# A change to a kernel

A Trainium2 kernel in Tile. Each change is traced through the code before it is run; then its result is given, and at the end why.

## The inputs

From the reference program:

~~~python
D_MODEL = 1024
BATCH = 1
SEQ = 2048
DEPTH = 1
CTX_LEN = 256
GRID_W = 64
EPS = 1e-6
NEG_INF = -1e30
GDN_HEADS = 4
GDN_DK = 128
GDN_DV = 128
GDN_QKV = GDN_HEADS * (2 * GDN_DK + GDN_DV)
GDN_WIDTH = GDN_HEADS * GDN_DV
SHORT_CONV = 5
CHUNK = 64
ATT_HEADS = 8
ATT_KV_HEADS = 2
ATT_GROUP = ATT_HEADS // ATT_KV_HEADS
ATT_HD = 64
ATT_WIDTH = ATT_HEADS * ATT_HD
ATT_KV_WIDTH = ATT_KV_HEADS * ATT_HD
WINDOW = 128
ATT_BLOCK = 128
ROPE_BASE = 10000.0
AXIS_DIM = ATT_HD // 2
STATE_SIZES = (GDN_QKV, 2 * GDN_HEADS, 2 * GDN_HEADS, ATT_KV_WIDTH, ATT_KV_WIDTH)
REST_SIZES = (GDN_WIDTH, ATT_WIDTH, ATT_WIDTH, D_MODEL, D_MODEL)
N_STATE = GDN_QKV + 4 * GDN_HEADS + 2 * ATT_KV_WIDTH
N_IN = N_STATE + GDN_WIDTH + 2 * ATT_WIDTH + 2 * D_MODEL
kernel_name = 'hybrid_gdn_swa_prefix_dit'
_drawn_inputs = setup_inputs
def setup_inputs(seed: int = 0) -> dict:
    key = jax.random.key(seed)
    ks = jax.random.split(key, 18)
    f32 = jnp.float32
    def nrm(k, shape, s):
        return jax.random.normal(k, shape, f32) * s
    x = nrm(ks[0], (BATCH, SEQ, D_MODEL), 1.0)
    c = nrm(ks[1], (BATCH, D_MODEL), 1.0)
    ctx = nrm(ks[2], (BATCH, CTX_LEN, D_MODEL), 1.0)
    c_ctx = nrm(ks[3], (D_MODEL,), 1.0)
    norm_w = 1.0 + nrm(ks[4], (DEPTH, D_MODEL), 0.02)
    w_mod = nrm(ks[5], (DEPTH, D_MODEL, 3 * D_MODEL), 0.5 * D_MODEL ** -0.5)
    b_mod = nrm(ks[6], (DEPTH, 3 * D_MODEL), 0.01)
    w_in = nrm(ks[7], (DEPTH, D_MODEL, N_IN), D_MODEL ** -0.5)
    conv_w = nrm(ks[8], (DEPTH, SHORT_CONV, GDN_QKV), SHORT_CONV ** -0.5)
    a_log = jnp.log(jax.random.uniform(ks[9], (DEPTH, 2, GDN_HEADS), f32, 1.0, 16.0))
    dt = jnp.exp(jax.random.uniform(ks[10], (DEPTH, 2, GDN_HEADS), f32, math.log(1e-3), math.log(1e-1)))
    dt_bias = dt + jnp.log(-jnp.expm1(-dt))
    gdn_norm_w = 1.0 + nrm(ks[11], (DEPTH, GDN_DV), 0.02)
    q_norm_w = 1.0 + nrm(ks[12], (DEPTH, ATT_HD), 0.02)
    k_norm_w = 1.0 + nrm(ks[13], (DEPTH, ATT_HD), 0.02)
    sink = nrm(ks[14], (DEPTH, ATT_HEADS), 0.5)
    w_proj_a = nrm(ks[15], (DEPTH, GDN_WIDTH, D_MODEL), GDN_WIDTH ** -0.5)
    w_proj_b = nrm(ks[16], (DEPTH, ATT_WIDTH, D_MODEL), ATT_WIDTH ** -0.5)
    w_out = nrm(ks[17], (DEPTH, D_MODEL, D_MODEL), D_MODEL ** -0.5)
    return {'x': x, 'c': c, 'ctx': ctx, 'c_ctx': c_ctx, 'norm_w': norm_w, 'w_mod': w_mod,
            'b_mod': b_mod, 'w_in': w_in, 'conv_w': conv_w, 'a_log': a_log, 'dt_bias': dt_bias,
            'gdn_norm_w': gdn_norm_w, 'q_norm_w': q_norm_w, 'k_norm_w': k_norm_w, 'sink': sink,
            'w_proj_a': w_proj_a, 'w_proj_b': w_proj_b, 'w_out': w_out}
def setup_inputs(seed=0):
    import zlib
    import numpy as np
    out = dict(_drawn_inputs(seed))
    spreads = {}
    factors = {'ctx': 7.737,
     'c_ctx': 3.769,
     'norm_w': 8.0,
     'b_mod': 8.0,
     'a_log': 3.843,
     'gdn_norm_w': 8.0,
     'q_norm_w': 8.0,
     'k_norm_w': 8.0,
     'sink': 8.0}
    for name, (base, spread) in spreads.items():
        noise = np.random.default_rng([zlib.crc32(name.encode()), seed]).standard_normal(out[name].shape)
        drawn = base * np.exp(spread * noise) if base else spread * noise
        out[name] = jnp.asarray(drawn.astype(out[name].dtype))
    for name, factor in factors.items():
        out[name] = (out[name] * factor).astype(out[name].dtype)
    return out
~~~

## The kernel

This version passes the check below. Parts that the changes do not touch are left out, as marked.

~~~python
from contextlib import ExitStack, nullcontext
import numpy as np
import concourse.bass as bass
import concourse.tile as tile
from concourse import mybir
F32 = mybir.dt.float32
F32R = mybir.dt.float32r
BF16 = mybir.dt.bfloat16
AF = mybir.ActivationFunctionType
ALU = mybir.AluOpType
AX = mybir.AxisListType
PSUM = bass.MemoryType.PSUM
DRAM = bass.MemoryType.DRAM
L, LC, D = 2048, 256, 1024
KT = D // 128
NB, NCB = L // 128, LC // 128
NC = NB + NCB
H = 4
EPS = 1e-6
C_ST, C_QB = 1536, 2320
C_ZA, C_ZB, C_GA, C_GB = 1808, 2832, 3344, 4368
NST = 272
VB, SB, KB = 1, 1, 1
def f32(ap):
    return ap.bitcast(F32)
def hybrid(tc, ins, out, dbg=None, upto=9):
    nc = tc.nc
    V, S, G, T = nc.vector, nc.scalar, nc.gpsimd, nc.tensor
    ctx = ExitStack()
    with ctx:
        _hybrid(ctx, tc, nc, V, S, G, T, ins, out, dbg, upto)
def _hybrid(ctx, tc, nc, V, S, G, T, ins, out, dbg, upto):
    dma = nc.sync.dma_start
    adma = nc.scalar.dma_start
    dram = ctx.enter_context(tc.tile_pool(name="dram", bufs=1, space=DRAM))
    cst = ctx.enter_context(tc.tile_pool(name="cst", bufs=1))
    pers = ctx.enter_context(tc.tile_pool(name="pers", bufs=1))
    def dscr(name, shape, dt=F32):
        return dram.tile(shape, dt, name=name)
    def mem(tag):
        if dbg is not None:
            print("MEM", tag, tile.free_sbuf_bytes_per_partition(tc))
    def dump(name, t):
        if dbg is not None and name in dbg:
            dma(dbg[name], t)
    ident = cst.tile([128, 128], F32, name="ident")
    dma(ident, ins["k_mats"][0])
    identr = cst.tile([128, 128], F32R, name="identr")
    V.tensor_copy(identr, ident)
    w_in = ins["w_in"][0]
    expo = cst.tile([128, 2], F32, name="expo")
    V.memset(expo[:, 0:1], -0.5)
    V.memset(expo[:, 1:2], 0.5)
    def rsq(o, x, j=0):
        G.tensor_tensor(o, x, expo[:, j:j + 1].to_broadcast(list(x.shape)), op=ALU.pow)
    modA = pers.tile([128, KT, 2], F32, name="modA")
    modB = pers.tile([128, KT, 2], F32, name="modB")
    silc = pers.tile([128, KT, 2], F32, name="silc")
    bg = pers.tile([128, NC, 16], F32, name="bg")
    al = pers.tile([128, 8], F32, name="al")
    dtb = pers.tile([128, 8], F32, name="dtb")
    rstd = pers.tile([128, NC], F32, name="rstd")
    beta = pers.tile([128, NC, 8], F32, name="beta")
    g = pers.tile([128, NC, 8], F32, name="g")
    ghi = pers.tile([128, NC, 8], F32R, name="ghi")
    glo = pers.tile([128, NC, 8], F32R, name="glo")
# ... lines 67 to 88 left out
    ysp = many("ysp", 4, [128, KT, 512])
# ... lines 90 to 92 left out
    def hpool(name, groups):
        p = tc.tile_pool(name=name, bufs=1, side="right", reuse_waits="tile")
        hpools.append(p)
        p_ = p.__enter__()
        for gi in groups:
            n = LC if gi == 4 else 512
            hh[gi] = p_.tile([128, KT, n], F32R, name=f"hh{gi}", tag=f"hh{gi}")
            hl[gi] = p_.tile([128, KT, n], F32R, name=f"hl{gi}", tag=f"hl{gi}")
        return p_
# ... lines 102 to 105 left out
    def psum_phase(side, **banks):
        if pst[side]:
            pst[side][0].__exit__(None, None, None)
            pst[side] = None
        if banks:
            pst["n"] += 1
            pool = tc.tile_pool(name=f"ps{pst['n']}", bufs=1, space=PSUM, side=side, reuse_waits="tile")
            pst[side] = (pool, pool.__enter__(), banks)
            for tag, n in banks.items():
                pst[side][1].tile([128, 1024 if tag == "sc" else 512], F32, name=f"{tag}_", tag=tag, bufs=n)
    def psum(tag, shape, dt=F32, name=None):
        _, p, banks = pst["left" if tag in pst["left"][2] else "right"]
        return p.tile(shape, dt, name=name or tag, tag=tag, bufs=banks[tag])
    def acc(shape, dt=F32, name="acc"):
        return psum("acc", shape, dt, name)
    psum_phase("left", acc=3)
    psum_phase("right", hps=4, kt=1)
    def hsrc(c):
        if c < NCB:
            return hh[4][:, :, c * 128:c * 128 + 128], hl[4][:, :, c * 128:c * 128 + 128]
        b = c - NCB
        o = (b % 4) * 128
        return hh[b // 4][:, :, o:o + 128], hl[b // 4][:, :, o:o + 128]
    def scalars1():
# ... lines 130 to 133 left out
        V.tensor_scalar(beta, beta, 1.0, None, op0=ALU.add)
        V.reciprocal(beta, beta)
        buf = py.tile([128, 516], F32, name="spb", tag="y", bufs=4)
# ... lines 137 to 140 left out
        V.tensor_scalar(d, e, 2.0, None, op0=ALU.add)
        V.reciprocal(d, d)
        V.tensor_tensor(e, e, d, op=ALU.mult)
        V.tensor_tensor(d, e, e, op=ALU.mult)
        p = py.tile([128, 512], F32, name="spp", tag="cacc")[:, 0:144].rearrange("p (c n) -> p c n", n=8)
# ... lines 146 to 149 left out
        V.tensor_tensor(p, p, e, op=ALU.mult)
        V.tensor_scalar(xx, xx, 0.0, None, op0=ALU.max)
        V.scalar_tensor_tensor(p, p, 2.0, xx, op0=ALU.mult, op1=ALU.add)
        V.tensor_tensor(g, p, al.unsqueeze(1).to_broadcast(sh), op=ALU.mult)
        V.tensor_copy(ghi, g)
        V.tensor_tensor(glo, g, f32(ghi), op=ALU.subtract)
    def decays(pool, matr, c, le, ge):
        dps = psum("gps", [128, H, 128], name="dps")
        n = 0
        for d, m in ((0, le), (1, ge)):
            for gx in (ghi, glo):
                gm = (pool.tile([128, H, 128], F32R, name="gm", bufs=2) if n < 2 else pb.tile([128, H, 128], F32R, name="gm", tag="dtl", bufs=1) if n == 2 else pb.tile([128, H, 128], F32R, name="gm", tag="st"))
# ... lines 162 to 169 left out
        dt = pb.tile([128, H, 128], F32, name="dt", tag="o")
        S.activation(dt, dps, AF.Exp)
        adma(Dsp[c], dt)
    def mod_gate(pool, ones):
        for n in range(2):
            cs_ = slice(2 * D + n * 512, 2 * D + n * 512 + 512)
            gacc = pool.tile([128, 512], F32, name="gacc", bufs=1)
            for k in range(KT):
                wm = pool.tile([128, 512], F32, name="wmg", bufs=2)
# ... lines 179 to 186 left out
            grow = ev.tile([1, 512], F32, name="grow", tag="rt")
# ... lines 188 to 192 left out
    def weights(src, kt, by_act=False):
        wh = wq.tile([128, KT, 128], F32R, name="wh")
        wl = wq.tile([128, KT, 128], F32R, name="wl")
        for k in range(0, kt, 4):
            wr = wq.tile([128, 4, 128], F32, name="wr", bufs=2)
            dma(wr, src[k * 128:(k + 4) * 128].rearrange("(k p) c -> p k c", p=128))
            if by_act:
                S.copy(wh[:, k:k + 4], wr)
            else:
                G.tensor_scalar(wh[:, k:k + 4], wr, 1.0, 1.0, op0=ALU.mult, op1=ALU.mult)
            V.tensor_tensor(wl[:, k:k + 4], wr, f32(wh[:, k:k + 4]), op=ALU.subtract)
        return wh, wl
    ORDER = [8, 9, 10, 11, 4, 5, 6, 7]
    if True:
        px_ = tc.tile_pool(name="p0x", bufs=4, reuse_waits="tile")
        px = px_.__enter__()
        pm_ = tc.tile_pool(name="p0m", bufs=1, side="right", reuse_waits="tile")
        pm = pm_.__enter__()
        rows = pm.tile([40, 128], F32, name="rows")
# ... lines 212 to 216 left out
        craw = pm.tile([128, 40], F32, name="craw")
# ... lines 218 to 220 left out
        ct = pm.tile([128, KT, 2], F32, name="ct")
        S.activation(ct, cc_, AF.Tanh, scale=0.5)
        V.scalar_tensor_tensor(ct, ct, 1.0, cc_, op0=ALU.add, op1=ALU.mult)
        V.tensor_scalar(silc, ct, 0.5, None, op0=ALU.mult)
        sil4 = pm.tile([128, KT, 4], F32R, name="sil4")
        V.tensor_copy(sil4[:, :, 0:2], silc)
        V.tensor_tensor(sil4[:, :, 2:4], silc, f32(sil4[:, :, 0:2]), op=ALU.subtract)
        sel = pm.tile([4, 2], F32, name="sel")
        V.tensor_tensor(sel, ident[0:4, 0:2], ident[0:4, 2:4], op=ALU.add)
        def load_x(c):
            xt = px.tile([128, D], F32, name="xt")
            src = ins["ctx"][0, c * 128:(c + 1) * 128] if c < NCB else ins["x"][0, (c - NCB) * 128:(c - NCB + 1) * 128]
            dma(xt, src)
            return xt
        def norm_x(c, xt):
            ss = px.tile([128, 2], F32, name="ss")
            for j in range(2):
                junk = px.tile([128, 512], BF16, name="junk", bufs=1)
# ... lines 239 to 241 left out
                else:
                    junk2 = px.tile([128, 512], BF16, name="junk2", bufs=1)
# ... lines 244 to 248 left out
        modT = pm.tile([128, 16, 2], F32, name="modT")
        for j in range(2):
            mps = [psum("acc" if n == 0 else "hps", [4, 512], name=f"mps{n}") for n in range(2)]
            for k in range(KT):
                wm = pm.tile([128, D], F32, name="wm", bufs=7)
                wm_dma = dma(wm, ins["w_mod"][0, k * 128:(k + 1) * 128, j * D:j * D + D])
                wmh = pm.tile([128, D], F32R, name="wmh", bufs=2)
                wml = pm.tile([128, D], F32R, name="wml", bufs=2)
# ... lines 257 to 266 left out
            mrow = pm.tile([4, D], F32, name="mrow", tag="wm", bufs=7)
# ... lines 268 to 278 left out
        def make_h(xts, hi, lo, cc):
            n = len(xts) * 128
            for k in range(0, KT, 2):
                h32 = px.tile([128, 2, 256], F32, name="h32", bufs=2)
                for i in range(2):
                    ps = psum("hps", [128, 512])
                    for j, xt in enumerate(xts):
                        T.transpose(ps[:, j * 128:(j + 1) * 128], xt[:, (k + i) * 128:(k + i + 1) * 128], ident)
                    S.activation(h32[:, i, :n], ps[:, :n], AF.Identity, scale=modA[:, k + i, cc:cc + 1],
                                 bias=modB[:, k + i, cc:cc + 1])
                G.tensor_scalar(hi[:, k:k + 2], h32[:, :, :n], 1.0, 1.0, op0=ALU.mult, op1=ALU.mult)
                V.tensor_tensor(lo[:, k:k + 2], h32[:, :, :n], f32(hi[:, k:k + 2]), op=ALU.subtract)
# ... lines 291 to 293 left out
        pa_ = tc.tile_pool(name="p1a", bufs=2, side="right", reuse_waits="tile")
        pa = pa_.__enter__()
        pw_ = tc.tile_pool(name="p1w", bufs=1, side="right", reuse_waits="tile")
        pw = pw_.__enter__()
        make_h(pre, hh[4], hl[4], 1)
        def tm_weights(col, n):
            wh = pw.tile([128, KT, NST], F32R, name="wh", tag="wh")
            wl = pw.tile([128, KT, NST], F32R, name="wl", tag="wl")
            for k in range(KT):
                wr = pw.tile([128, NST], F32, name="wr", tag="wr", bufs=3)
                dma(wr[:, :n], w_in[k * 128:(k + 1) * 128, col:col + n])
                S.copy(wh[:, k, :n], wr[:, :n])
                V.tensor_tensor(wl[:, k, :n], wr[:, :n], f32(wh[:, k, :n]), op=ALU.subtract)
            return wh[:, :, :n], wl[:, :, :n]
        def tm_dense(c, wh, wl, n):
            ps = acc([128, 512], name="tmps")
            xh, xl = hsrc(c)
            for k in range(KT):
                T.matmul(ps[:, :n], lhsT=xh[:, k], rhs=wh[:, k], start=k == 0, stop=False)
                T.matmul(ps[:, :n], lhsT=xl[:, k], rhs=wh[:, k], start=False, stop=False)
                T.matmul(ps[:, :n], lhsT=xh[:, k], rhs=wl[:, k], start=False, stop=k == KT - 1)
            return ps[:, :n]
# ... lines 316 to 320 left out
        def norm_w(pool, nm):
            wn = pool.tile([128, 2, 64], F32, name="wn", bufs=1)
            with tc.issue_after(wm_dma.ins):
                dma(wn[:, 0], ins[nm].to_broadcast([128, 64]))
            x, y = (wn[:, j].rearrange("p (a h f) -> p a h f", a=2, h=2) for j in range(2))
            G.tensor_copy(y[:, :, 0], x[:, :, 1])
            G.tensor_copy(y[:, :, 1], x[:, :, 0])
            return wn
        wn = norm_w(pa, "k_norm_w")
        def qk_norm_rope(pool, bufs, ps, nh, c, wn):
            ps = ps.rearrange("p (h d) -> p h d", d=64)
            sq = pool.tile([128, 4, 64], F32, name="sq", tag="sq", bufs=bufs)
            S.activation(sq[:, :nh], ps, AF.Square)
            ss = pool.tile([128, 4], F32, name="ssn", bufs=bufs)
# ... lines 335 to 337 left out
            xn = pool.tile([128, 4, 64], F32, name="xn", bufs=bufs)[:, :nh]
# ... lines 339 to 343 left out
            cw = pool.tile([128, 2, 64], F32, name="cw", bufs=bufs)
# ... lines 345 to 347 left out
            t2 = pool.tile([128, 4, 64], F32, name="t2", tag="sq", bufs=bufs)[:, :nh]
# ... lines 349 to 356 left out
        def state_pair(c, pss):
            vst = pa.tile([128, 2, 2, 2, 64], F32R, name="vst", bufs=VB)
            sq = pa.tile([128, 4, 64], F32, name="sq", bufs=SB)
# ... lines 360 to 366 left out
            ss = pa.tile([128, 4], F32, name="ssn")
# ... lines 368 to 370 left out
            xn = pa.tile([128, 4, 64], F32, name="xn", bufs=SB)
# ... lines 372 to 377 left out
            else:
                cw = pa.tile([128, 2, 2, 64], F32, name="cw")
# ... lines 380 to 382 left out
                t2 = pa.tile([128, 4, 64], F32, name="t2", tag="sq", bufs=SB)
# ... lines 384 to 392 left out
            kh = pa.tile([128, 4, 2, 2, 64], F32R, name="kh", bufs=KB)
# ... lines 394 to 396 left out
            ks = pa.tile([128, 2, 2, 2, 128], F32, name="ks", bufs=KB)
# ... lines 398 to 405 left out
        def q_block(pool, c, hv, ps, wn):
            y = qk_norm_rope(pool, 2, ps, 4, c, wn)
            qh = pb.tile([128, 4, 2, 64], F32R, name="qh", tag="st")
            S.copy(qh[:, :, 0], y)
            V.tensor_tensor(qh[:, :, 1], y, f32(qh[:, :, 0]), op=ALU.subtract)
            kt = psum("zt", [128, 4, 128], F32R)
            for h in range(4):
                T.transpose(kt[:, h], qh[:, h].rearrange("p x d -> p (x d)"), identr)
            qs = pb.tile([128, 4, 128], F32, name="qs", tag="o")
            S.copy(qs, f32(kt))
            adma(Qsp[c - NCB, :, hv * 4:hv * 4 + 4], qs)
        mem("p1a")
        state_pair(0, [tm_dense(c, wh, wl, NST) for c in range(NCB)])
        for gi in range(8):
# ... lines 420 to 427 left out
            if gi == 7:
                px_.__exit__(None, None, None)
                wq_ = tc.tile_pool(name="wts", bufs=2, reuse_waits="tile")
# ... lines 431 to 437 left out
    pers2_ = tc.tile_pool(name="pers2", bufs=1)
    pers2 = pers2_.__enter__()
    mats = pers2.tile([128, 5, 128], F32, name="mats")
    dma(mats, ins["k_mats"][1:6].rearrange("m p c -> p m c"))
    le, ge, gt, lt, ones = (mats[:, j] for j in range(5))
    br = pers2.tile([128, NC, 8], F32, name="br")
    brs = pers2.tile([128, NC, 8], F32, name="brs")
    npre = pers2.tile([128, NC, 8], F32, name="npre")
    suf = pers2.tile([128, NC, 8], F32, name="suf")
    tot = pers2.tile([128, NC, 8], F32, name="tot")
    ssk = pers2.tile([128, NC, H], F32, name="ssk")
    rk2 = pers2.tile([128, NC, H], F32, name="rk2")
    rin = pers2.tile([128, NC, H], F32, name="rin")
    alpha = pers2.tile([128, NB, H], F32, name="alpha")
    cw = pers2.tile([128, 12, 5], F32, name="cw")
    def fm_dense(ps, w, xh, xl, kt=KT):
        wh, wl = w
        for k in range(kt):
            T.matmul(ps, lhsT=wh[:, k], rhs=xh[:, k], start=k == 0, stop=False)
            T.matmul(ps, lhsT=wh[:, k], rhs=xl[:, k], start=False, stop=False)
            T.matmul(ps, lhsT=wl[:, k], rhs=xh[:, k], start=False, stop=k == kt - 1)
    def scalars2(pool):
# ... lines 460 to 468 left out
        V.tensor_tensor(brs, br, suf, op=ALU.mult)
        for j in range(2):
            ps = psum("zt", [72, 128])
            T.transpose(ps, br[:, j * 9:j * 9 + 9].rearrange("p c d -> p (c d)"), ident)
            bt = pool.tile([72, 128], F32, name="bt", tag="st")
# ... lines 474 to 476 left out
    ev_ = tc.tile_pool(name="ev", bufs=2, reuse_waits="tile")
    ev = ev_.__enter__()
    py_ = tc.tile_pool(name="p1y", bufs=2, reuse_waits="tile")
    py = py_.__enter__()
    pb_ = tc.tile_pool(name="p1b", bufs=2, reuse_waits="tile")
# ... lines 482 to 485 left out
    def conv(y, m, n):
        a = py.tile([128, 512], F32, name="cacc")[:, :n]
        S.activation(a, y[:, 0:n], AF.Copy, scale=cw[:, m, 0:1])
        for t in range(1, 5):
            V.scalar_tensor_tensor(a, y[:, t:t + n], cw[:, m, t:t + 1], a, op0=ALU.mult, op1=ALU.add)
        S.activation(y[:, 0:n], a, AF.Tanh, scale=0.5)
        last_conv[0] = V.scalar_tensor_tensor(a, y[:, 0:n], 1.0, a, op0=ALU.add, op1=ALU.mult)
        return a
    def decay_of(h, c0, nn):
        dt = pb.tile([128, 4, 128], F32, name="dtl", bufs=1)[:, :nn]
        dma(dt, Dsp[c0:c0 + nn, :, h].rearrange("c p i -> p c i"))
        return dt
    def spill_blocks(d, t, c0, nn, h):
        for b in range(2):
            r = slice(b * 64, b * 64 + 64)
            dma(Nsp[d][c0:c0 + nn, h, b].rearrange("c r i -> r c i"), t[r, :, r])
        dma(offsp[d][c0:c0 + nn, :, h].rearrange("c r i -> r c i"), t[64:128, :, 0:64])
    def finish(m, z, c0, n):
# ... lines 504 to 508 left out
        if m < 4:
            dma(qTsp[h, :, b0 * 128:b0 * 128 + n], z)
            kT = pb.tile([128, 4, 128], F32, name="kTl", tag="st")
# ... lines 512 to 514 left out
        ps = psum("zt", [128, 4, 128])
        for j in range(nn):
            T.transpose(ps[:, j], zc[j], ident)
        if m < 8:
            dt = decay_of(h, c0, nn)
            for j in range(nn):
                junk = pb.tile([128, 128], BF16, name="junk", bufs=1)
# ... lines 522 to 526 left out
            p = pb.tile([128, 4, 128], F32, name="p", tag="o")[:, :nn]
# ... lines 528 to 532 left out
        if m >= 4:
            st = pb.tile([128, 4, 128], F32, name="st")[:, :nn]
            S.copy(st, ps[:, :nn])
            spill((ksp if m < 8 else vsp)[c0:c0 + nn, :, h], st)
        if 4 <= m < 8:
# ... lines 538 to 540 left out
            pt = pb.tile([128, 4, 128], F32, name="pt", tag="o")[:, :nn]
            S.copy(pt, pps[:, :nn])
            spill_blocks(0, pt, c0, nn, h)
    def qkv(order, after, w=None, beside=()):
        w = w or weights(w_in[:, order[0] * 128:order[0] * 128 + 128], KT)
        beside = iter(beside)
        for mi, m in enumerate(order):
# ... lines 548 to 550 left out
            for si, (xh, xl, c0, n) in enumerate(segs):
                ps = acc([128, 512], name="lps")[:, :n]
                fm_dense(ps, w, xh, xl)
                y = py.tile([128, 516], F32, name="y", bufs=4)
# ... lines 555 to 587 left out
    dc_ = tc.tile_pool(name="decay", bufs=1, side="right", reuse_waits="tile")
    dc = dc_.__enter__()
    def all_decays():
        matr = ev.tile([128, 4, 128], F32R, name="matr", tag="rt")[:, 0:2]
        V.tensor_copy(matr, mats[:, 2:4])
        scalars1()
        for c in range(NC):
            decays(dc, matr, c, le, ge)
            yield
# ... lines 597 to 601 left out
    def q_pass(pool):
        wn = norm_w(pool, "q_norm_w")
        for hv in range(2):
            wh = pool.tile([128, KT, 256], F32R, name="qwh", bufs=1)
            wl = pool.tile([128, KT, 256], F32R, name="qwl", bufs=1)
            col = C_QB + hv * 256
            for k in range(0, KT, 2):
                wr = wq.tile([128, 2, 256], F32, name="wrq", tag="wr")
# ... lines 610 to 616 left out
    with tc.tile_pool(name="q_pass", bufs=2, side="right", reuse_waits="tile") as pq:
        jobs = q_pass(pq)
        qkv([0, 1, 2, 3], None, None, jobs)
        for _ in jobs:
            pass
    bs_ = tc.tile_pool(name="base", bufs=1, side="right", reuse_waits="tile")
    bs = bs_.__enter__()
    def runs(chunks):
        out = []
        for i, c in enumerate(chunks):
            if out and c == out[-1][1] + out[-1][2]:
                out[-1][2] += 1
            else:
                out.append([i, c, 1])
        return out
    def base(si, npool, pool, fr, bk):
        n = 8 * len(fr)
        h1 = max(32, n)
        N = npool.tile([128, 64, 64], F32, name="N")
        nb = npool.tile([128, 64], F32, name="nb")
# ... lines 637 to 644 left out
        for q in range(4):
# ... lines 646 to 648 left out
            V.tensor_tensor(N[h1:h1 + n, r, 0:w], N[h1:h1 + n, r, 0:w],
                            nb[h1:h1 + n, r].unsqueeze(2).to_broadcast([n, 16, w]), op=ALU.mult)
        yield 9
        A = N[0:h1 + n]
        for m in range(1, 63):
            tmp = pool.tile([128, 1376], F32, name="btmp")
# ... lines 655 to 658 left out
            V.tensor_tensor(A[:, m + 1:, 0:m], A[:, m + 1:, 0:m], tv, op=ALU.add)
            yield 2 * (65 + 1.04 * r * m) / 1e3
        for q in range(4):
            r, w = slice(q * 16, q * 16 + 16), 64 - q * 16
# ... lines 663 to 665 left out
        for d, chunks in ((0, fr), (1, bk)):
            p0 = d * h1
            dma(Xset[d][si].rearrange("c h b r j -> (c h b) (r j)"), N[p0:p0 + n].rearrange("p r j -> p (r j)"))
            for ci, c in enumerate(chunks):
                Xsp[d][c] = Xset[d][si][ci]
        yield 1
    def base4(fr, bk):
        N = bs2.tile([128, 64, 64], F32, name="N")
        nb = bs2.tile([128, 64], F32, name="nb")
        buf = bs2.tile([128, 1376], F32, name="btmp")
        X = buf[:, 0:1024].rearrange("p (r s) -> p r s", s=16)
# ... lines 677 to 684 left out
        for q in range(4):
            G.memset(X[q * 32:q * 32 + 32].rearrange("p r s -> p (r s)")[:, 16 * q:16 * q + 976:65], 1.0)
        yield
        for q in range(4):
            r, w = slice(q * 16, q * 16 + 16), q * 16 + 16
            V.tensor_tensor(N[0:32, r, 0:w], N[0:32, r, 0:w], nc_[:, 0:w].unsqueeze(1).to_broadcast([32, 16, w]), op=ALU.mult)
            V.tensor_tensor(N[0:32, r, 0:w], N[0:32, r, 0:w], nb[0:32, r].unsqueeze(2).to_broadcast([32, 16, w]), op=ALU.mult)
        for q in range(1, 4):
            dma(N[q * 32:q * 32 + 32], N[0:32])
        yield
        for m in range(63):
            r, n = 63 - m, m // 4 + 1
# ... lines 697 to 700 left out
            if m % 6 == 5:
                yield
        for d, chunks in ((0, fr), (1, bk)):
            for ci, c in enumerate(chunks):
                for q in range(4):
                    p0 = q * 32 + d * 16 + ci * 8
                    dma(X4sp[d, ci, q], X[p0:p0 + 8])
        yield
    def rest(ev, m, by_act):
        col, dst, mm = ((C_ZA, zasp, m) if m < 4 else (C_ZB, zbsp, m - 4) if m < 8 else
                        (C_GA, gasp, m - 8) if m < 16 else (C_GB, gbsp, m - 16))
        w = weights(w_in[:, col + mm * 128:col + mm * 128 + 128], KT, by_act)
        return w, dst, mm
    def rest_run(ev, job, m, gi):
        w, dst, mm = job
        ps = acc([128, 512], name="rps")
        fm_dense(ps, w, hh[gi], hl[gi])
        t = ev.tile([128, 512], F32, name="rt", bufs=2)
        S.activation(t, ps, AF.Tanh, scale=0.5)
        if m < 8:
            V.scalar_tensor_tensor(t, t, 1.0, ps, op0=ALU.add, op1=ALU.mult)
        (dma if m < 8 else adma)(dst[gi][mm], t)
    BESIDE = 15
    PACE = -1
    NWO = 5
    LAT = lambda *cs: [NCB + c for c in cs]
# ... lines 727 to 730 left out
    def gates(ms, gis, beside=(), by_act=False):
        beside = iter(beside)
        job = rest(ev, ms[0], by_act)
        for i, m in enumerate(ms):
            for j, gi in enumerate(gis):
                rest_run(ev, job, m, gi)
                if j == 0:
                    nxt = rest(ev, ms[i + 1], by_act) if i + 1 < len(ms) else None
                    next(beside, None)
            job = nxt
    bs2_ = tc.tile_pool(name="base2", bufs=1, reuse_waits="tile")
    bs2 = bs2_.__enter__()
    with tc.tile_pool(name="gate", bufs=1, reuse_waits="tile") as gp:
        gates(list(range(24)), (2, 3), mod_gate(gp, ones), by_act=True)
    LAST = (LAT(14, 15), LAT(0, 1))
# ... lines 746 to 750 left out
    last_base = base4(*LAST)
    next(last_base)
    mem("r1a")
    bs_.__exit__(None, None, None)
# ... lines 755 to 757 left out
    def paced(i):
        return tc.issue_after(units_done[i]) if 0 <= i < len(units_done) else nullcontext()
    def att_consts(pool):
        kc = pool.tile([128, 2, 2, LC], F32R, name="kc")
        for h in range(2):
            dma(f32(kc[:, h]), Ksp[h, :, :, 0:LC].rearrange("x p t -> p x t"))
        vc = pool.tile([128, NCB, 2, 128], F32R, name="vc")
        dma(f32(vc), Vsp[0:NCB].rearrange("c p h x -> p c h x"))
        band = pool.tile([128, 9, 128], F32, name="band", bufs=1)
# ... lines 767 to 770 left out
        sk = pool.tile([128, 2, 8], F32, name="sk")
# ... lines 772 to 774 left out
    def attention(pool, big, blocks, cc):
        kc, vc, sk, band = cc
        def queries(n):
            lo_b, hi_b = max(n - 1, 0), min(n + 1, NB - 1)
            nw_ = hi_b - lo_b + 1
            W = nw_ * 128
            t0 = (NCB + lo_b) * 128
            qT = pool.tile([128, 8, 128], F32R, name="qT")
            dma(f32(qT), Qsp[n])
            kw = big.tile([128, 2, 2, 384], F32R, name="kw")
            for h in range(2):
                dma(f32(kw[:, h, :, :W]), Ksp[h, :, :, t0:t0 + W].rearrange("x p t -> p x t"))
            vw = pool.tile([128, 3, 2, 128], F32R, name="vw", bufs=2)
            dma(f32(vw[:, :nw_]), Vsp[NCB + lo_b:NCB + hi_b + 1].rearrange("c p h x -> p c h x"))
            return kw, vw, qT, nw_
        def scores(n, kv, qq):
            kw, vw, qT, nw_ = qq
            W = nw_ * 128
            p = big.tile([128, 4, 640], F32, name="pr", bufs=3)
            sm = pool.tile([128, 4, 4], F32, name="sm", bufs=3)
# ... lines 795 to 808 left out
            es = pool.tile([128, 4], F32, name="es")
# ... lines 810 to 817 left out
        def weighted(n, kv, qq, p):
            kw, vw, qT, nw_ = qq
            szb = pool.tile([64, 4, 128], F32, name="szb", bufs=1)
# ... lines 821 to 825 left out
            for kb in range(nk):
# ... lines 827 to 829 left out
                ph = big.tile([128, 4, 128], F32R, name="ph")
                S.copy(ph, pt)
                pl = pool.tile([128, 4, 128], F32R, name="pl")
# ... lines 833 to 835 left out
                last = T.matmul(av, lhsT=v, rhs=pl, start=False, stop=kb == nk - 1)
            units_done.append(last.ins)
            t = pool.tile([64, 4, 128], F32, name="avt", bufs=1)
            S.copy(t, av[64:128])
# ... lines 840 to 844 left out
        def start(i):
            n, kv = units[i]
            if n not in qs:
                qs[n] = queries(n)
            pr[i] = scores(n, kv, qs[n])
        AHEAD = 2
# ... lines 851 to 856 left out
    def in_step(products):
        first = None
        for h in range(H):
            for p in products:
                with tc.issue_after(first.ins) if first else nullcontext():
                    i = p(h)
                first = i
    def merge(pool, cs):
        hs = range(H)
        Xs, offs, tp = [], [], []
        for d, c in enumerate(cs):
            X = pool.tile([128, H, 128], F32, name=f"mx{d}", bufs=2)
            G.memset(X, 0.0)
            if c in LAST[d]:
                x4 = pool.tile([128, 4, H, 16], F32, name="x4")
# ... lines 872 to 880 left out
            off = pool.tile([128, H, 64], F32, name=f"moff{d}", bufs=2)
            dma(off[64:128], offsp[d][c])
            Xs.append(X)
            offs.append(off)
        for d in range(2):
            tps = psum(f"mg{d}", [128, H, 128], name="mtp")
            for h in hs:
                if d == 0:
                    T.transpose(tps[:, h], Xs[0][:, h], ident)
                else:
                    T.transpose(tps[:, h, 64:128], Xs[1][64:128, h], ident[64:128, 64:128])
            tp.append(tps)
        brb = [br[:, c, d * 4:d * 4 + 4].unsqueeze(2).to_broadcast([128, H, 64]) for d, c in enumerate(cs)]
        y0, y1 = offs[0], pool.tile([128, H, 64], F32, name="my1")
        W, X = pool.tile([128, H, 128], F32, name="mw", bufs=2), Xs[1]
# ... lines 896 to 912 left out
    def scan_consts(pool):
        gw = pool.tile([128, 1], F32, name="gw")
        dma(gw, ins["gdn_norm_w"][0].rearrange("(p o) -> p o", o=1))
        V.tensor_scalar(gw, gw, 0.5, None, op0=ALU.mult)
        al2 = pool.tile([128, NB, H], F32, name="al2")
        V.tensor_tensor(al2, alpha, alpha, op=ALU.mult)
        V.tensor_scalar(al2, al2, 1.0 / 128, None, op0=ALU.mult)
        return gw, al2
    def finalize(pool, b, o, cs, d):
        gw, al2 = cs
        ss = pool.tile([128, H], F32, name="fss", bufs=2)
        for h in range(H):
            junk = pool.tile([128, 128], BF16, name="fjunk")
# ... lines 926 to 930 left out
        V.tensor_tensor(o, o, ss.unsqueeze(2).to_broadcast([128, H, 128]), op=ALU.mult)
        sza = pool.tile([128, H, 128], F32, name="sza", bufs=2)
        dma(sza, zasp[b // 4][:, :, b % 4 * 128:b % 4 * 128 + 128].rearrange("h p t -> p h t"))
        def rest():
            ps = psum(f"mg{1 - d}", [128, H, 128], name="fps")
            for h in range(H):
                T.transpose(ps[:, h], o[:, h], ident)
            V.scalar_tensor_tensor(sza, ps, gw, sza, op0=ALU.mult, op1=ALU.mult)
            dma(yasp[b // 4][:, :, b % 4 * 128:b % 4 * 128 + 128].rearrange("h p t -> p h t"), sza)
        return rest
    def scan(pool, pool2, cs, after):
        state = [None, None]
        orders = ([0, 1] + LAT(*range(NB)), [1, 0] + LAT(*range(NB - 1, -1, -1)))
        seen = set()
        late = []
        last_S = [None]
        def bc(t, d, c):
            return t[:, c, d * 4:d * 4 + 4].unsqueeze(2).to_broadcast([128, H, 128])
        def chain(d, st, W):
            c = orders[d][st]
            last = st == NC - 1
            k4 = pool.tile([128, H, 128], F32, name=f"k4{d}", bufs=2)
            if not last:
                dma(k4, ksp[c])
            x = pool.tile([128, H, 128], F32, name=f"x{d}", bufs=2)
# ... lines 956 to 958 left out
            if S0 is not None:
                kT4 = pool.tile([128, H, 128], F32, name=f"kT{d}")
# ... lines 961 to 970 left out
            if not last:
                v3 = pool.tile([128, H, 128], F32, name=f"v3{d}")
                V.tensor_tensor(v3, vps, bc(brs, d, c), op=ALU.mult)
            v2 = None
            if c >= NCB:
                v2 = pool.tile([128, H, 128], F32, name=f"v2{d}", bufs=2)
                for h in range(H):
                    S.activation(v2[:, h], vps[:, h], AF.Copy, scale=br[:, c, d * 4 + h:d * 4 + h + 1])
            if not last:
# ... lines 980 to 982 left out
                S1 = pool.tile([128, H, 128], F32, name=f"S{d}", bufs=2)
# ... lines 984 to 992 left out
        def output(d, st, S0, v2):
            c = orders[d][st]
            b = c - NCB
            qT4 = pool2.tile([128, H, 128], F32, name=f"qT{d}", bufs=2)
            dma(qT4, qTsp[:, :, b * 128:(b + 1) * 128].rearrange("h p t -> p h t"))
            qd = pool2.tile([128, H, 128], F32, name=f"qd{d}", bufs=2)
# ... lines 999 to 1005 left out
            oa = pool2.tile([128, H, 128], F32, name=f"oa{d}", bufs=2)
# ... lines 1007 to 1017 left out
            if b in seen:
                late.append((b, oa, d))
            else:
                dma(osp[b], oa.rearrange("p h d -> p (h d)"))
                seen.add(b)
        W = merge(pool, [orders[d][0] for d in range(2)])
        for st in range(NC):
            r = [chain(d, st, W[d]) for d in range(2)]
            ready = [finalize(pool2, b, oa, cs, d) for b, oa, d in late]
            late.clear()
            if st + 1 < NC:
                W = merge(pool, [orders[d][st + 1] for d in range(2)])
# ... lines 1030 to 1034 left out
            if 2 <= st < NC - 2:
                with tc.high_priority(-after), tc.issue_after(last_S[0].ins):
                    next(last_base, None)
        for b, oa, d in late:
            finalize(pool2, b, oa, cs, d)()
    with tc.tile_pool(name="scan", bufs=1, side="right", reuse_waits="tile") as scp:
        scl_ = tc.tile_pool(name="scan2", bufs=1, reuse_waits="tile")
        scl = scl_.__enter__()
        cs = scan_consts(scl)
        gates(list(range(4)), (1, 0))
        first = tc.cur_priority
        with tc.high_priority(first):
            scan(scp, scl, cs, first)
        gates(list(range(4, BESIDE)), (1, 0))
        mem("r1b")
        scl_.__exit__(None, None, None)
    bs2_.__exit__(None, None, None)
    def proj_w():
        wp.extend([hA.tile([128, 4, D], F32R, name=f"wp{x}", tag=f"h{x}{a}") for x in "hl"] for a in range(2))
        for j in range(2):
            cs_ = slice(j * 512, j * 512 + 512)
            for a, nm in enumerate(("w_proj_a", "w_proj_b")):
                wh, wl = wp[a]
                for k in range(4):
                    wr = wq.tile([128, 512], F32, name="wpr", tag="wr", bufs=2)
                    dma(wr, ins[nm][0, k * 128:k * 128 + 128, cs_])
                    S.copy(wh[:, k, cs_], wr)
                    G.tensor_tensor(wl[:, k, cs_], wr, f32(wh[:, k, cs_]), op=ALU.subtract)
            yield
    def load_y(pool, gi):
        yy = []
        for src, po, tags in ((yasp, wq, ("wh", "wl")), (ybsp, pool, ("ybh", "ybl"))):
            hs, ls = [], []
            for k in range(4):
                if k % 2 == 0:
                    yh = po.tile([128, 2, 512], F32R, name="yh", tag=tags[0])
                    yl = po.tile([128, 2, 512], F32R, name="yl", tag=tags[1])
                yr = wq.tile([128, 512], F32, name="yr", tag="wr", bufs=2)
                dma(yr, src[gi][k])
                last["yh", k] = S.copy(yh[:, k % 2], yr)
                last["yl", k] = V.tensor_tensor(yl[:, k % 2], yr, f32(yh[:, k % 2]), op=ALU.subtract)
                hs.append(yh[:, k % 2])
                ls.append(yl[:, k % 2])
            yy.append((hs, ls))
        return yy
    def project(pool, wp, gi, yy=None, first=-99):
        yy = yy or load_y(pool, gi)
        for m in range(KT):
            i = first + m
            us = []
            ms = slice(m * 128, m * 128 + 128)
            for j, tsp in enumerate((gasp, gbsp)):
                ps = acc([128, 512], name="pps")
                (wh, wl), (hs, ls) = wp[j], yy[j]
                with paced(i):
                    for k in range(4):
                        T.matmul(ps, lhsT=wh[:, k, ms], rhs=hs[k], start=k == 0, stop=False)
                        T.matmul(ps, lhsT=wh[:, k, ms], rhs=ls[k], start=False, stop=False)
                        T.matmul(ps, lhsT=wl[:, k, ms], rhs=hs[k], start=False, stop=k == 3)
                if j == 0:
                    t = ev.tile([128, 512], F32, name="ta", tag="rt", bufs=2)
                else:
                    t = pool.tile([128, 512], F32, name="tb")
                dma(t, tsp[gi][m])
                V.scalar_tensor_tensor(t, t, 1.0, ps, op0=ALU.add, op1=ALU.mult)
                us.append(t)
            (V if gi == 3 else G).tensor_tensor(us[0], us[0], us[1], op=ALU.add)
            dma(ysp[gi][:, m], us[0])
    psum_phase("left")
    psum_phase("right")
    psum_phase("left", acc=1)
    psum_phase("right", sc=2, pt=2, av=1)
    al_ = tc.tile_pool(name="attl", bufs=2, reuse_waits="tile")
    al = al_.__enter__()
    ar_ = tc.tile_pool(name="attr", bufs=2, side="right", reuse_waits="tile")
    ar = ar_.__enter__()
    attention(al, ar, [4 * gi + j for gi in (1, 2, 0, 3) for j in range(4)], att_consts(al))
    gates(list(range(BESIDE, 24)), (1, 0))
    wp, last = [], {}
    halves = proj_w()
    with tc.tile_pool(name="proj", bufs=2, reuse_waits="tile") as pj:
        next(halves)
        yy = load_y(pj, 1)
        next(halves)
        for j, gi in enumerate((1, 2, 0)):
            project(pj, wp, gi, yy, 8 * j + 8 + PACE)
            yy = None
        mem("r2")
        psum_phase("right")
        psum_phase("left")
        psum_phase("left", acc=8)
        p_last = tc.cur_priority
        project(pj, wp, 3)
    ar_.__exit__(None, None, None)
    al_.__exit__(None, None, None)
    EN = mybir.EngineType
    hpools.pop().__exit__(None, None, None)
    with tc.tile_pool(name="p4h", bufs=1, side="right", reuse_waits="tile") as hr, \
            tc.tile_pool(name="p4e", bufs=1, side="right", reuse_waits="tile") as er, \
            tc.tile_pool(name="p4l", bufs=1, reuse_waits="tile") as el, \
            tc.tile_pool(name="p4", bufs=1, reuse_waits="tile") as p4:
        units = [(gi, j * 256) for gi in (1, 2, 0, 3) for j in range(2)]
        OPS = {"P1": ("A11", "B11"), "P2": ("A12", "B21"), "P3": ("S4", "B22"), "P7": ("S3", "T3"),
               "P6": ("S2", "T2"), "P5": ("S1", "T1"), "P4": ("A22", "T4")}
        seq = [(u, nm) for nm in OPS for u in range(2)] + [(u, nm) for u in range(2, 8) for nm in OPS]
        NP = 6
        BH = lambda pool, nm: pool.tile([128, 4, 512], F32R, name=nm)
        home = {"B11": er, "B21": er, "B22": el, "B12": el}
        B = {nm: po.tile([128, 4, 512], F32, name=nm, tag=nm) for nm, po in home.items()}
# ... lines 1144 to 1146 left out
        A, Y = {}, {}
        def load_w(nm):
            i, j = int(nm[1]) - 1, int(nm[2]) - 1
            adma(B[nm], ins["w_out"][0, i * 512:i * 512 + 512, j * 512:j * 512 + 512].rearrange("(k p) c -> p k c", p=128))
        def load_quad(u, nm):
            gi, o = units[u]
            if nm == "A2":
                t = p4.tile([128, 8, 128], F32, name="yA2", tag=f"yA2{u % 2}")
                adma(t, ysp[gi][:, :, o + 128:o + 256])
                Y[u, "A21"], Y[u, "A22"] = t[:, 0:4], t[:, 4:8]
                return
            c = int(nm[2]) - 1
            po = {(0, "A11"): el, (0, "A12"): er, (1, "A11"): er}.get((u % 2, nm), p4)
            Y[u, nm] = po.tile([128, 4, 128], F32, name=f"y{nm}", tag=f"y{nm}{u % 2}")
            adma(Y[u, nm], ysp[gi][:, c * 4:c * 4 + 4, o:o + 128])
        def split_lo(nm, eng, src=None, place=None):
            if place:
                lo[nm] = home[place].tile([128, 4, 512], F32R, name=nm + "l", tag=place)
            eng.tensor_tensor(lo[nm], B[src or nm], f32(hi[nm]), op=ALU.subtract)
        def pair(k):
            j = k % NP
            A[k] = [(el, er, hr)[min(j, 2)].tile([128, 4, 128], F32R, name=f"a{x}", tag=f"a{j}{x}") for x in "hl"]
        def his(k):
            if k not in A:
                pair(k)
            u, nm = seq[k]
            S.copy(A[k][0], Y[u, OPS[nm][0]])
        def los(k):
            u, nm = seq[k]
            (G if nm == "P4" else V).tensor_tensor(A[k][1], Y[u, OPS[nm][0]], f32(A[k][0]), op=ALU.subtract)
# ... lines 1177 to 1200 left out
        for nm in ("B22", "T3"):
            lo[nm] = BH(hr, nm + "l")
        for nm in ("T2", "T1", "T4"):
            hi[nm] = BH(hr, nm + "h")
        def s3(u, eng):
            eng.tensor_tensor(Y[u, "A21"], Y[u, "A11"], Y[u, "A21"], op=ALU.subtract)
            Y[u, "S3"] = Y[u, "A21"]
        def s2(u, eng):
            Y[u, "S2"] = wq.tile([128, 4, 128], F32, name="s2", tag="wr", bufs=2)
            eng.tensor_tensor(Y[u, "S2"], Y[u, "A22"], Y[u, "S3"], op=ALU.subtract)
        def s4(u):
            V.tensor_tensor(Y[u, "A12"], Y[u, "A12"], Y[u, "S2"], op=ALU.subtract)
            Y[u, "S4"] = Y[u, "A12"]
        def s1(u, eng):
            eng.tensor_tensor(Y[u, "A11"], Y[u, "S2"], Y[u, "A11"], op=ALU.add)
            Y[u, "S1"] = Y[u, "A11"]
        R, held, early = {}, {}, {}
        outs = [(u, q) for u, nm in seq for q in {"P2": ["00"], "P5": ["11", "01"], "P4": ["10"]}.get(nm, [])]
        X = {}
        def load_x(j):
            if j < len(outs):
                u, q = outs[j]
                gi, o = units[u]
                r, c = int(q[0]), int(q[1])
                rows = slice(gi * 512 + o + r * 128, gi * 512 + o + r * 128 + 128)
                xr = p4.tile([128, 512], F32, name="xr", bufs=4)
                dma(xr, ins["x"][0, rows, c * 512:c * 512 + 512])
                X[u, q] = xr, out[0, rows, c * 512:c * 512 + 512], gbc[:, c * 512:c * 512 + 512], j
        def store(u, q, t, eng):
            xr, dst, gate, j = X.pop((u, q))
            eng.tensor_tensor(t, t, gate, op=ALU.mult)
            (V if u == 7 else G).tensor_tensor(xr, t, xr, op=ALU.add)
            dma(dst, xr)
            load_x(j + 4)
        def outputs(k):
# ... lines 1236 to 1238 left out
            if nm == "P1":
                held[u] = wq.tile([128, 2, 512], F32, name="hold", tag="wh")
                S.copy(held[u][:, 0], ps)
            elif nm == "P2":
                og = ev.tile([128, 512], F32, name="og", tag="rt")
# ... lines 1244 to 1246 left out
                else:
                    store(u, "00", og, gp)
            elif nm == "P6":
                V.tensor_tensor(held[u][:, 0], ps, held[u][:, 0], op=ALU.add)
                V.tensor_tensor(held[u][:, 1], R[u, "P7"], held[u][:, 0], op=ALU.add)
            elif nm == "P5":
                h2 = wq.tile([128, 2, 512], F32, name="hold2", tag="wl")
# ... lines 1254 to 1258 left out
                if u == 7:
                    xr, dst, gate, _ = X[u, "10"]
                    V.tensor_tensor(held[u][:, 1], held[u][:, 1], gate, op=ALU.mult)
                    V.tensor_tensor(xr, xr, held[u][:, 1], op=ALU.add)
            elif nm == "P4" and u == 7:
                xr, dst, gate, _ = X[u, "10"]
                V.tensor_tensor(held[u][:, 0], ps, gate, op=ALU.mult)
                V.tensor_tensor(xr, held[u][:, 0], xr, op=ALU.add)
                dma(dst, xr)
            elif nm == "P4":
                V.tensor_tensor(held[u][:, 1], ps, held[u][:, 1], op=ALU.add)
                store(u, "10", held[u][:, 1], gp)
        def product(k):
            u, nm = seq[k]
            b = OPS[nm][1]
            ps = R[u, nm] = acc([128, 512], name=nm)
            (h, l), wh, wl = A[k], hi[b], lo[b]
            for j in range(4):
                T.matmul(ps, lhsT=h[:, j], rhs=wh[:, j], start=j == 0, stop=False)
                T.matmul(ps, lhsT=h[:, j], rhs=wl[:, j], start=False, stop=False)
                T.matmul(ps, lhsT=l[:, j], rhs=wh[:, j], start=False, stop=j == 3)
        with tc.manual_schedule(engines={EN.DVE, EN.Activation, EN.Pool, EN.PE}):
            split_lo("B21", V)
# ... lines 1282 to 1284 left out
            gbc = p4.tile([128, D], F32, name="gbc")
# ... lines 1286 to 1289 left out
            his(3)
# ... lines 1291 to 1296 left out
            for k in range(len(seq) + 1):
                u, i = divmod(k, 7)
                if i == 0 and 2 <= u < 7:
                    for nm in ("A11", "A12", "A2"):
                        load_quad(u + 1, nm)
                if k + 4 < len(seq):
                    los(k + 4)
                if k == 0:
                    S.copy(hi["T2"], B["B11"])
                    s3(1, V)
                    s2(1, V)
                    s4(1)
                elif k == 1:
                    split_lo("T3", V, "B12")
                elif k == 3:
                    split_lo("T2", V, "B11", "B12")
                    V.tensor_tensor(B["B22"], B["B22"], B["B11"], op=ALU.subtract)
                elif k == 4:
                    S.copy(hi["T1"], B["B22"])
                    s1(0, V)
                    s1(1, V)
                    V.tensor_tensor(B["B21"], B["B21"], B["B11"], op=ALU.subtract)
                elif k == 5:
                    S.copy(hi["T4"], B["B21"])
                    split_lo("T1", V, "B22", "B11")
                elif k == 7:
                    split_lo("T4", V, "B21", "B22")
                    load_quad(2, "A11")
                    load_quad(2, "A12")
                elif k == 9:
                    load_quad(2, "A2")
                    for u in range(2):
                        store(u, "00", *early[u])
                elif k == 11:
                    s3(2, V)
                    s2(2, V)
                    s4(2)
                    s1(2, G)
                if k + 6 < len(seq):
                    u, nm = seq[k + 6]
                    if u > 2 and nm == "P2":
                        s3(u, G)
                        s2(u, V)
                    elif u > 2 and nm == "P7":
# ... lines 1341 to 1351 left out
    wq_.__exit__(None, None, None)
    psum_phase("left")
def constants():
    i = np.arange(128)
# ... lines 1356 to 1360 left out
    cols = np.tile(np.arange(64, dtype=np.float32), L // 64)
# ... lines 1362 to 1368 left out
_INS = ["x", "c", "ctx", "c_ctx", "norm_w", "w_mod", "b_mod", "w_in", "conv_w", "a_log", "dt_bias",
        "gdn_norm_w", "q_norm_w", "k_norm_w", "sink", "w_proj_a", "w_proj_b", "w_out"]
def kernel(**inputs):
# ... lines 1372 to 1377 left out
    for n, a in host.items():
        arrays[f"in_{n}_dram"] = a
        aps[n] = nc.dram_tensor(f"in_{n}_dram", a.shape, mybir.dt.from_np(a.dtype), kind="ExternalInput").ap()
    o = nc.dram_tensor("out_0_dram", (1, L, D), F32, kind="ExternalOutput").ap()
# ... lines 1382 to 1386 left out
~~~

## The check

Each version is built for the chip and then run in the instruction-level simulator with its race detector on. The run must end, and the outputs must be finite and agree with the reference within bounds. A version can fail by a data race, a semaphore race, a deadlock, NaN or inf, wrong values, a read of memory that it has not written, or a refusal by the build. The simulator fills memory that was never written with NaN and refuses most reads of bytes that still belong to an earlier tile. Tile gives a tile its slot at its first write; tiles of one tag take their slots in the order in which the code first writes them, while other ready work may be reordered; a deadlock over slots is found when the kernel is built.

## Change 1, to the kernel above

~~~diff
--- before.py
+++ after.py
@@ -1077,8 +1077,9 @@
                 ls.append(yl[:, k % 2])
             yy.append((hs, ls))
         return yy
-    def project(pool, wp, gi, yy=None, first=-99):
+    def project(pool, wp, gi, yy=None, first=-99, late=()):
         yy = yy or load_y(pool, gi)
+        left = []
         for m in range(KT):
             i = first + m
             us = []
@@ -1091,6 +1092,9 @@
                         T.matmul(ps, lhsT=wh[:, k, ms], rhs=hs[k], start=k == 0, stop=False)
                         T.matmul(ps, lhsT=wh[:, k, ms], rhs=ls[k], start=False, stop=False)
                         T.matmul(ps, lhsT=wl[:, k, ms], rhs=hs[k], start=False, stop=k == 3)
+                if m in late:
+                    us.append((ps, tsp))
+                    continue
                 if j == 0:
                     t = ev.tile([128, 512], F32, name="ta", tag="rt", bufs=2)
                 else:
@@ -1098,8 +1102,25 @@
                 dma(t, tsp[gi][m])
                 V.scalar_tensor_tensor(t, t, 1.0, ps, op0=ALU.add, op1=ALU.mult)
                 us.append(t)
+            if m in late:
+                left.append(late_sum(gi, m, us))
+                continue
             (V if gi == 3 else G).tensor_tensor(us[0], us[0], us[1], op=ALU.add)
             dma(ysp[gi][:, m], us[0])
+        return left
+    def late_sum(gi, m, us):
+        def run():
+            ts = [pool.tile([128, 512], F32, name=nm, tag=tag, bufs=2)
+                  for pool, nm, tag in ((ev, "ta", "rt"), (wq, "tb", "wr"))]
+            for t, (_, tsp) in zip(ts, us):
+                dma(t, tsp[gi][m])
+            yield
+            for t, (ps, _) in zip(ts, us):
+                V.scalar_tensor_tensor(t, t, 1.0, ps, op0=ALU.add, op1=ALU.mult)
+            V.tensor_tensor(ts[0], ts[0], ts[1], op=ALU.add)
+            dma(ysp[gi][:, m], ts[0])
+            yield
+        return run()
     psum_phase("left")
     psum_phase("right")
     psum_phase("left", acc=1)
@@ -1124,7 +1145,7 @@
         psum_phase("left")
         psum_phase("left", acc=8)
         p_last = tc.cur_priority
-        project(pj, wp, 3)
+        sums67 = project(pj, wp, 3, late=(6, 7))
     ar_.__exit__(None, None, None)
     al_.__exit__(None, None, None)
     EN = mybir.EngineType
@@ -1278,6 +1299,8 @@
                 T.matmul(ps, lhsT=h[:, j], rhs=wl[:, j], start=False, stop=False)
                 T.matmul(ps, lhsT=l[:, j], rhs=wh[:, j], start=False, stop=j == 3)
         with tc.manual_schedule(engines={EN.DVE, EN.Activation, EN.Pool, EN.PE}):
+            for j in sums67:
+                next(j)
             split_lo("B21", V)
             his(2)
             for q in ((0, "A2"), (1, "A12"), (1, "A2")):
@@ -1287,6 +1310,7 @@
             for j in range(4):
                 load_x(j)
             los(2)
+            next(sums67[0])
             his(3)
             los(3)
             split_lo("B22", V)
@@ -1303,6 +1327,7 @@
                     los(k + 4)
                 if k == 0:
                     S.copy(hi["T2"], B["B11"])
+                    next(sums67[1])
                     s3(1, V)
                     s2(1, V)
                     s4(1)
@@ -1336,8 +1361,8 @@
                     u, nm = seq[k + 6]
                     if u > 2 and nm == "P2":
                         s3(u, G)
+                    elif u > 2 and nm == "P7":
                         s2(u, V)
-                    elif u > 2 and nm == "P7":
                         s4(u)
                         s1(u, G)
                 if k + 5 < len(seq):
~~~

### Trace

1. The diff, hunk by hunk.
   - `project` gains `late=()` and a list `left`. No buffer is touched.
   - For `m in late`, the `acc` tile is kept in `us` as `(ps, tsp)`. The `ta`/`tb` tiles, the gate load, the sums and the `ysp` store are skipped, and a `late_sum` generator is appended to `left`.
   - `late_sum` takes `ta` from `ev` tag `rt` and `tb` from `wq` tag `wr`. It loads `tsp[gi][m]`, yields, does two `scalar_tensor_tensor` and one add on V, stores `ysp[gi][:, m]`, and yields again.
   - The gi 3 call passes `late=(6, 7)` and keeps `sums67`.
   - The manual block first starts both generators. `next(sums67[0])` follows `los(2)`, and `next(sums67[1])` follows the `hi["T2"]` copy at k == 0.
   - `s2(u, V)` for u > 2 moves from the P2 branch to the P7 branch, ahead of `s4`.

2. Python control. Is every `next` legal and every name bound? `late_sum` has two yields, and each generator receives exactly two `next` calls, so StopIteration is not raised. `return run()` binds gi, m and us per call. `us` is fresh for each m and holds two pairs, because `continue` sits in the j loop for both j. `ev` and `wq` are names of `_hybrid`; `wq_` exits only at the end, and no printed line closes `ev`. For gi 1, 2 and 0, `late` is empty, so those calls run the old statements. This closes.

3. Pool lifetime. The generators run after `pj`, `ar_` and `al_` are closed. Do they touch tiles of those pools? Their tiles come from `ev` and `wq`, and `ps` comes from the left `acc` pool opened by `psum_phase("left", acc=8)`, which closes on the last line. The matmuls reading `wp` and `yy` are still written inside `project`, so their readers are recorded before the closed space is reused. This closes.

4. PSUM slots. Eight `acc` tiles of 512 fp32 fill eight 2 KiB banks. `project(pj, wp, 3)` takes 16 tiles: m=0 has slots 0 and 1, m=3 has 6 and 7, m=4 has 0 and 1, m=5 has 2 and 3, m=6 has 4 and 5, m=7 has 6 and 7. m=6 waits for m=2 to be read and m=7 for m=3, both by ordinary V instructions in `project`. Then product 0 takes slot 0, product 3 slot 3, product 4 slot 4 and product 6 slot 6.
   Can a product wait for a sum that itself waits for that product? Slots 4 and 5 are freed by `next(sums67[0])`, ahead of the k loop. Slots 6 and 7 are freed at k == 0 by V. The sums need only the m=6 and m=7 matmuls, written before any product, and the gate loads. Products 0 to 3 need the slots of m=4 and m=5, freed inside `project`. No cycle appears.
   The first matmul of each late group has `start=k == 0`, and the group owns its bank, so a neighbour's start does not clear its `has_written` bits, and no start clears a held value: the Trainium skill's PSUM page limits the clear to the bits of the one bank holding the output.

5. Tag `wr` of `wq`, two slots of 2048 bytes; `tb` is 512 × 4 = 2048 bytes, so nothing grows. Earlier holders are the `yr` tiles, read by S and V in `load_y`. In code order the next holders are tb6, tb7, s2 of unit 0, s2 of unit 1, s2 of unit 2.
   Is s2 of unit 0 written on a manual engine before tb6 is read? The line numbers settle its place. The prologue prints `split_lo("B21", V)`, `his(2)`, the loads, `load_x`, `los(2)`, `his(3)`, `los(3)` and `split_lo("B22", V)`, the last at old line 1292; `s2` is defined only just above. With one line each for the `q` loop's body and the `gbc` load, old lines 1281 to 1292 are accounted for. P3 of unit 0 is `seq[4]` and reads S4, whose `los(4)` comes at k = 0, so unit 0's s2 belongs in 1293-1296, after `next(sums67[0])`. tb6 has had its last V read by then. Unit 1's `s2(1, V)` follows `next(sums67[1])` at k == 0, so tb7 is also released first. No slot deadlock follows.

6. Tag `rt` of `ev`, two slots. In `project`, `ta` for m = 0 to 5 alternates; ta6 reuses the slot of m=4 and ta7 that of m=5, each freed by the `ysp` store. The next users are `og` of units 0 and 1, in `outputs` of P2, `seq[2]` and `seq[3]`. Unit 0's og takes ta6's slot, whose last reader is the `ysp` store after `next(sums67[0])`. Unit 1's og takes ta7's slot, freed by the store issued after V's k == 0 work. Both ogs may stay until `store(u, "00", *early[u])` at k == 9, which no late tile waits for. This closes.

7. V queue before the first sum: `split_lo("B21")`, `los(2)`, then the three late instructions. These wait for the m=6 matmuls, the two gate DMAs and their slots. The gate DMAs wait for `yr` and ta m=4 readers in earlier program text. Nothing V holds behind the sum feeds them. For the second sum, V also has `los(3)`, `split_lo("B22", V)`, the left-out 1293-1296 and `los(4)` before it, and none of the printed ones needs m=7's tiles. SP is not a manual engine, so its loads may be placed when ready. This holds.

8. Operands. `scalar_tensor_tensor(t, t, 1.0, ps, ...)` has one PSUM input and one SBUF input, which the skill allows for VectorE. Both operands of the add start at partition 0. `dma(t, tsp[gi][m])` loads a [128, 512] fp32 gate tile, the shape the old line loaded. The gate blocks for group 3 were stored by `gates(list(range(24)), (2, 3), ...)`, so each byte of `ta` and `tb` has a writer before its read. The arithmetic (tanh + 1) × projection, summed over two gates, is unchanged.

9. `ysp[3][:, 6]` and `[:, 7]` are now stored later. Who reads them? Units 6 and 7 have gi = 3. `load_quad(u + 1)` with u = 5 runs at k = 35, and unit 7 at k = 42. The stores are traced by k = 0, ahead of the reads, so the read-after-write is recorded in the right direction.

10. The moved `s2`. For u = 3, P2 is index 22, reached as k + 6 at k = 16; P7 is index 24, at k = 18. Does anything read S2 in between? S2's readers are `s4`, `s1` and the P6 operand (index 25). `s4` and `s1` come right after the new `s2`, and P6 is copied later. `s2` reads A22, which stays as loaded, and S3, written by `s3(u, G)` at k = 16. `s4` overwrites A12 at k = 18, after `los(22)` at that trip's head; P3's operand is index 23 = k + 5, taken by the `if k + 5` block below. For u = 7 the trips are k = 44 and 46, with the same distances. The `wr` slot is only requested later, so pressure falls.

11. Weighing. No step met a fault. The riskiest new access is tb6/tb7 in the two-slot `wr` tag shared with `s2`; `next(sums67[0])` before the remaining prologue and `next(sums67[1])` before `s2(1, V)` close it. The bodies of `outputs` and lines 1293-1296 are left out and leave some doubt. The forecast is a pass.

Verdict before the run: it passes the check (chance of passing: 86 in 100).

### Result

The version passed the check. It also gave the right result on a Trainium2 chip.

## Why change 1 passed

A near version deadlocked:

~~~text
DeadlockException: Deadlock detected!
Tile xr_19746 (needed by I-19747, InstDMACopy from kernel.py::1248) is waiting for a slot of tag 'xr' (without tag= or offset=, a tile's tag is its name) of pool 'p4' (bufs=4); all of that tag's slots are held by xr_19534, xr_19536, xr_19538, xr_19540.
Tile s2_19558 (needed by I-19559, InstTensorTensor from kernel.py::1231) is waiting for a slot of tag 'wr' of pool 'wts' (bufs=2); all of that tag's slots are held by s2_19551, tb_19521.
If the tiles on a line above must be live at the same time, raise bufs= for their tag or give some of them another tag.
  line 1407, in kernel: with tile.TileContext(nc, schedule_with_timeline_sim=True) as tc:
~~~

From that version to this one:

~~~diff
--- before.py
+++ after.py
@@ -1328,9 +1328,9 @@
                 if k == 0:
                     S.copy(hi["T2"], B["B11"])
+                    next(sums67[1])
                     s3(1, V)
                     s2(1, V)
                     s4(1)
                 elif k == 1:
-                    next(sums67[1])
                     split_lo("T3", V, "B12")
                 elif k == 3:
~~~

The most fragile place is tag `wr` of pool `wts`, two slots. The first `next` on both generators runs `dma(t, tsp[gi][m])`, so tb6 and tb7 take both slots before any s2. The manual order then has `next(sums67[0])`, which performs tb6's last read and frees one slot for unit 0's s2. That s2 stays live until later uses: `s1(0, V)` at `k == 4` and the P6 operand.

Unit 1's s2 therefore needs tb7's slot, and only the sum in `next(sums67[1])` releases it. Here that call stands directly before `s3(1, V)` and `s2(1, V)` on the same manually ordered engine, so the slot is free in time.

The near version puts the call at `k == 1`, behind `s2(1, V)`. Its message names the result: s2_19558 waits while the slots are held by s2_19551 (likely unit 0's) and tb_19521 (likely tb7). V waits for a slot that only a later V instruction can free. The xr_19746 line is likely a consequence, since `load_x(j + 4)` follows stores behind the stalled V work.

The deciding rule is the check's, taken with the manual order on V: a slot is given at first write, in code order per tag, and a V instruction that waits for its slot holds up everything written after it on V. The message agrees with it. The near version yields no program.

The trace in hindsight. Step 5 decided the case: it lists the `wr` order as tb6, tb7, then the s2 tiles, and closes unit 1's s2 on `next(sums67[1])` standing before `s2(1, V)`, the very order whose reversal deadlocked. It placed unit 0's s2 in left-out lines by inference; the message, with one s2 and one tb holding the slots, agrees with that. Steps 6 and 7 also lean on left-out lines in `outputs` and the prologue. The pass settles the stated doubt about those lines: the build finds no slot cycle, and the outputs agree in the simulator and on the chip.

To carry over. When deferred work holds tiles of a tag that later manually ordered instructions also use, count the tag's slots and check that each deferred last read, where it is on the same manually ordered engine, stands before the first write that needs its slot.
